# A change to a kernel

A Trainium2 kernel in Tile. Each change is traced through the code before it is run; then its result is given, and at the end why.

## The inputs

From the reference program:

~~~python
D_MODEL = 2048
BATCH = 1
SEQ = 256
DEPTH = 1
BRANCH_WIDTH = 1024
N_BRANCH = 3
DIL_PAIRS = ((128, 1), (512, 4), (2048, 16))
N_DIL_GROUPS = 3
A_HEADS = 8
A_HEAD_DIM = 128
HY_BANDS = 16
HY_EMB_DIM = 1 + 2 * HY_BANDS
HY_FFN = 64
HY_ORDER = 2
HY_SHORT = 3
HY_TARGET = 1e-2
HY_FAST_PCT = 0.3
HY_SLOW_PCT = 1.5
C_HEADS = 8
C_QK_DIM = 64
C_V_DIM = 128
Q_BLOCK = 128
N_BUCKETS = 32
REL_MAX_DIST = 1024
N_BIAS_HEADS = N_DIL_GROUPS * A_HEADS + C_HEADS
NORM_EPS = 1e-6
NEG = -1e30
A_QKV_COLS = N_DIL_GROUPS * 3 * A_HEADS * A_HEAD_DIM
B_IN_COLS = (HY_ORDER + 1) * BRANCH_WIDTH
C_QKV_COLS = 2 * 2 * C_HEADS * C_QK_DIM + C_HEADS * C_V_DIM
MERGE_COLS = N_BRANCH * D_MODEL
COL_SIZES = (A_QKV_COLS, BRANCH_WIDTH, B_IN_COLS, BRANCH_WIDTH, C_QKV_COLS, BRANCH_WIDTH, MERGE_COLS)
IN_COLS = int(sum(COL_SIZES))
SPLITS = [int(s) for s in np.cumsum(COL_SIZES)[:-1]]
kernel_name = "hybrid_dilated_hyena_diffattn_encoder"
_drawn_inputs = setup_inputs
def setup_inputs(seed: int = 0) -> dict:
    key = jax.random.key(seed)
    ks = jax.random.split(key, 20)
    f32 = jnp.float32
    nrm = lambda k, shape, s: jax.random.normal(k, shape, f32) * s
    return {
        "x": nrm(ks[0], (BATCH, SEQ, D_MODEL), 1.0),
        "norm_g": 1.0 + nrm(ks[1], (DEPTH, D_MODEL), 0.02),
        "final_g": 1.0 + nrm(ks[2], (D_MODEL,), 0.02),
        "w_in": nrm(ks[3], (DEPTH, D_MODEL, IN_COLS), D_MODEL ** -0.5),
        "merge_b": nrm(ks[4], (DEPTH, N_BRANCH, D_MODEL), 0.02),
        "rel_bias": nrm(ks[5], (N_BUCKETS, N_BIAS_HEADS), 0.2),
        "hy_conv": nrm(ks[6], (DEPTH, HY_SHORT, B_IN_COLS), HY_SHORT ** -0.5),
        "hy_w1": nrm(ks[7], (DEPTH, HY_EMB_DIM, HY_FFN), HY_EMB_DIM ** -0.5),
        "hy_b1": nrm(ks[8], (DEPTH, HY_FFN), 0.1),
        "hy_freq": 1.0 + nrm(ks[9], (DEPTH, 2, HY_FFN), 0.05),
        "hy_w2": nrm(ks[10], (DEPTH, HY_FFN, HY_FFN), HY_FFN ** -0.5),
        "hy_b2": nrm(ks[11], (DEPTH, HY_FFN), 0.1),
        "hy_w3": nrm(ks[12], (DEPTH, HY_FFN, HY_ORDER * 2 * BRANCH_WIDTH), 0.05 * HY_FFN ** -0.5),
        "hy_skip": nrm(ks[13], (DEPTH, HY_ORDER, BRANCH_WIDTH), 0.5),
        "diff_lam": nrm(ks[14], (DEPTH, 4, C_QK_DIM), 0.1),
        "diff_g": 1.0 + nrm(ks[15], (DEPTH, C_V_DIM), 0.02),
        "w_proj": nrm(ks[16], (DEPTH, N_BRANCH, BRANCH_WIDTH, D_MODEL), BRANCH_WIDTH ** -0.5),
        "w_out": nrm(ks[17], (DEPTH, D_MODEL, D_MODEL), D_MODEL ** -0.5),
    }
def setup_inputs(seed=0):
    import zlib
    import numpy as np
    out = dict(_drawn_inputs(seed))
    spreads = {}
    factors = {'norm_g': 4.696,
     'final_g': 7.653,
     'merge_b': 8.0,
     'hy_b1': 8.0,
     'hy_freq': 8.0,
     'hy_b2': 8.0,
     'diff_g': 64.0,
     'rel_bias': 3.768}
    for name, (base, spread) in spreads.items():
        noise = np.random.default_rng([zlib.crc32(name.encode()), seed]).standard_normal(out[name].shape)
        drawn = base * np.exp(spread * noise) if base else spread * noise
        out[name] = __import__('jax').numpy.asarray(drawn.astype(out[name].dtype))
    for name, factor in factors.items():
        out[name] = (out[name] * factor).astype(out[name].dtype)
    return out
~~~

## The kernel

This version passes the check below. Parts that the changes do not touch are left out, as marked.

~~~python
import math
from contextlib import ExitStack
import numpy as np
import concourse.bass as bass
import concourse.tile as tile
from concourse import mybir
from concourse._compat import with_exitstack
F32 = mybir.dt.float32
F32R = mybir.dt.float32r
AF = mybir.ActivationFunctionType
OP = mybir.AluOpType
S = 256
D = 2048
KT = 16
BW = 1024
HEADS = 8
NEG = 1e30
EPS = 1e-6
PSUM = bass.MemoryType.PSUM
DRAM = bass.MemoryType.DRAM
TWO_PI = 2.0 * math.pi
MAGIC = 12582912.0
# ... lines 23 to 25 left out
PI_CLAMP = 3.1415925
def _plan():
    cols_a_gate, cols_b, cols_b_gate = 9216, 10240, 13312
    cols_c, cols_c_gate, cols_m = 14336, 17408, 18432
    units = []
    b = lambda kind, c, **k: units.append(dict(kind=kind, lay="b", c=c, **k))
    def a(kind, cols, n, src="w_in", **k):
        nk = 2048 // n
        for t in range(KT // nk):
            units.append(dict(kind=kind, lay="a", cols=cols, n=n, nk=nk, t=t, src=src,
                              last=(t == KT // nk - 1), **k))
    for br, c0 in ((0, cols_a_gate), (1, cols_b_gate)):
        for i in range(8):
            b("gate", c0 + 128 * i, br=br, i=i)
    for qd in range(4):
        for s in range(3):
            for ct in range(2):
                b("conv", cols_b + s * BW + qd * 256 + ct * 128, s=s, qd=qd, ct=ct)
        h0 = 2 * qd
        vc = lambda g, h: g * 3072 + 2048 + h * 128
        a("av", [vc(0, h0), vc(0, h0 + 1), vc(1, h0), vc(1, h0 + 1)], 512, pair=qd, off=0)
        a("av", [vc(2, h0), vc(2, h0 + 1)], 256, pair=qd, off=512)
        for h in (h0, h0 + 1):
            for g in range(3):
                for s in range(2):
                    b("aqk", g * 3072 + s * 1024 + h * 128, h=h, g=g, s=s)
    for i in range(8):
        b("gate", cols_c_gate + 128 * i, br=2, i=i)
    for half in range(2):
        a("cv", [cols_c + 2048 + (4 * half + j) * 128 for j in range(4)], 512, half=half)
        for h in range(4 * half, 4 * half + 4):
            for s in range(2):
                b("cqk", cols_c + s * 1024 + h * 128, h=h, s=s)
    for n in range(3):
        for dp in range(8):
            for j in range(2):
                b("merge", cols_m + n * D + (2 * dp + j) * 128, n=n, d=2 * dp + j)
            units.append(dict(kind="proj", lay="p", n=n, dp=dp))
    for ch in range(4):
        a("out", [ch * 512 + 128 * j for j in range(4)], 512, src="w_out", ch=ch)
    return units
UNITS = _plan()
NU = len(UNITS)
def _stream(w_in, w_proj, w_out):
    ws = np.empty((NU, 128, 2048), w_in.dtype)
    wi = w_in.reshape(KT, 128, -1)
    wo = w_out.reshape(KT, 128, -1)
    wp = w_proj.reshape(3, 8, 128, D)
    for i, u in enumerate(UNITS):
        if u["lay"] == "b":
            ws[i].reshape(128, KT, 128)[:] = wi[:, :, u["c"]:u["c"] + 128].transpose(1, 0, 2)
        elif u["lay"] == "a":
            src = wi if u["src"] == "w_in" else wo
            dst = ws[i].reshape(128, u["nk"], u["n"])
            for j, c in enumerate(u["cols"]):
                dst[:, :, 128 * j:128 * j + 128] = \
                    src[u["t"] * u["nk"]:(u["t"] + 1) * u["nk"], :, c:c + 128].transpose(1, 0, 2)
        else:
            dst = ws[i].reshape(128, 2, 8, 128)
            for j in range(2):
                c = (2 * u["dp"] + j) * 128
                dst[:, j] = wp[u["n"], :, :, c:c + 128].transpose(1, 0, 2)
    return ws
def _order():
    return np.concatenate([np.arange(0, S, 2), np.arange(1, S, 2)])
def _bucket(rel):
    rel = np.asarray(rel)
    nb, me = 16, 8
    n = np.abs(rel)
    nf = np.maximum(n, 1).astype(np.float64)
    large = me + np.floor(np.log(nf / me) / math.log(1024 / me) * (nb - me) + 1e-9).astype(np.int64)
    large = np.minimum(large, nb - 1)
    return (rel > 0) * nb + np.where(n < me, n, large)
def _constants():
    c = {}
    m = np.arange(256) - 127
    d = np.clip(np.concatenate([2 * m - 1, 2 * m, 2 * m + 1]), -255, 255)
    oh = np.zeros((35, 768), np.float32)
    oh[_bucket(d), np.arange(768)] = -1.0
    oh[32] = np.where(np.abs(d) <= 64, 0.0, NEG)
    oh[33] = np.where(d % 4 == 0, 0.0, NEG)
    oh[34] = np.where(d % 16 == 0, 0.0, NEG)
    c["onehot"] = oh
    ind = np.zeros((3, 32), np.float32)
    for g in range(3):
        ind[g, 8 * g:8 * g + 8] = 1.0
    c["tabl"] = ind
    i = np.arange(128)[:, None].astype(np.float64)
    w = 2 * np.pi * (np.arange(128)[None] + 0.5) / 512
# ... lines 115 to 117 left out
    L = S
# ... lines 119 to 125 left out
    c["decay"] = np.ascontiguousarray(
        decay.reshape(2, 128, 4, 256).transpose(2, 1, 0, 3)).astype(np.float32)
    c["ident"] = np.eye(128, dtype=np.float32)
    return c
@with_exitstack
def trunk_kernel(ctx: ExitStack, tc: tile.TileContext, A, out, dbg=None):
    nc = tc.nc
    ctx.enter_context(tc.manual_schedule())
    base = ctx.enter_context(tc.tile_pool(name="base", bufs=1))
    psum = ctx.enter_context(tc.tile_pool(name="psum", bufs=1, space=PSUM))
    dram = ctx.enter_context(tc.tile_pool(name="dram", bufs=1, space=DRAM))
    phase = {}
    raw, hl, acc_of = {}, {}, {}
    def load(i):
        if i < NU:
            raw[i] = base.tile([128, 2048], F32, name=f"raw{i}", tag="raw", bufs=3)
            n = 2 if i < 3 else 1
            for h in range(n):
                c = slice(2048 // n * h, 2048 // n * (h + 1))
                nc.sync.dma_start(raw[i][:, c], A["ws"][i][:, c])
    def split_half(i, h):
        if i >= NU:
            return
        t = base.tile([128, 2, 1024], F32R, name=f"hl{i}_{h}", tag="hl", bufs=4)
        hl[i, h] = t
        src = raw[i][:, 1024 * h:1024 * h + 1024]
        nc.scalar.copy(t[:, 0], src)
        nc.vector.tensor_tensor(t[:, 1], src, t[:, 0].bitcast(F32), op=OP.subtract)
    def k1(name):
        return base.tile([128, 256], F32, name=name, tag="k1", bufs=8)
    def slab(name, shape, dt=F32):
        return base.tile(shape, dt, name=name, tag="slab", bufs=14)
    def k4(name, shape, dt=F32):
        return phase["ab"].tile(shape, dt, name=name, tag="k4", bufs=6)
    ab_ctx = ExitStack()
    phase["ab"] = ab_ctx.enter_context(tc.tile_pool(name="ab", bufs=1))
    ones = base.tile([128, 128], F32, name="ones")
    nc.vector.memset(ones, 1.0)
    eps = base.tile([128, 1], F32, name="eps")
    nc.vector.memset(eps, EPS)
    warm = base.tile([128, 1], F32, name="warm")
    norm_g = base.tile([128, KT], F32, name="norm_g")
    nc.scalar.dma_start(norm_g, A["norm_g"])
    raw[0] = base.tile([128, 2048], F32, name="raw0", tag="raw", bufs=3)
    xt = []
    for c in range(4):
        t = k4(f"xt{c}", [128, 4, 256])
        nc.sync.dma_start(t, A["xT"][:, 4 * c:4 * c + 4, :])
        xt.append(t)
        if c in (0, 2):
            h = slice(512 * c, 512 * c + 1024)
            nc.sync.dma_start(raw[0][:, h], A["ws"][0][:, h])
    for i in (1, 2):
        load(i)
    nc.scalar.activation(warm, eps, AF.Sqrt)
    def const(name, shape, eng=None, tag=None):
        if tag:
            t = base.tile(shape, F32, name=name, tag="k1", bufs=8)
        else:
            t = base.tile(shape, F32, name=name)
        (eng or nc.gpsimd).dma_start(t, A[name])
        return t
    oh = slab("oh", [35, 768])
    nc.gpsimd.dma_start(oh, A["onehot"])
    tabl = const("tabl", [35, 32])
    wps = psum.tile([128, 128], F32, name="wps", tag="pa")
    def warm_up(n):
        for j in range(n):
            nc.tensor.matmul(wps, ones, ones, start=j == 0, stop=j == n - 1)
    warm_up(18)
    ps_strip = psum.tile([32, 2, 512], F32, name="ps_strip", tag="pb")
    for j in range(2):
        nc.tensor.matmul(ps_strip[:, j, 0:384], tabl, oh[:, 384 * j:384 * j + 384], start=True, stop=True)
    warm_up(4)
    sq = [k4(f"sq{j}", [128, 4, 256]) for j in range(2)]
    sq += [slab(f"sq{j}", [128, 4, 256]) for j in (2, 3)]
    for c in range(4):
        nc.gpsimd.tensor_tensor(sq[c], xt[c], xt[c], op=OP.mult)
    for c in (0, 2):
        nc.gpsimd.tensor_tensor(sq[c], sq[c], sq[c + 1], op=OP.add)
    w1 = const("w1", [33, 128], tag="k1")
    zT = const("zT", [33, 256], tag="k1")
    fparam = const("fparam", [128, 4])
    w2 = const("w2", [64, 128], tag="k1")
    dft = slab("dft", [128, 4, 128])
    nc.gpsimd.dma_start(dft, A["dft"])
    idft = const("idft", [128, 4, 128])
    ident = const("ident", [128, 128])
    convw = const("convw", [128, 24, 3])
    merge_b = const("merge_b", [128, 48])
    diff_g = const("diff_g", [128, 1])
    convraw = []
    for j in range(2):
        t = base.tile([128, 260], F32, name=f"convraw{j}")
        nc.vector.memset(t[:, 0:1], 0.0)
        nc.vector.memset(t[:, 258:260], 0.0)
        convraw.append(t)
    xg = []
    for c in range(4):
        for k in range(4):
            if k % 2 == 0:
                t = slab(f"xg{c}_{k}", [128, 2, 512], F32R)
                xg.append(t)
            g = norm_g[:, 4 * c + k:4 * c + k + 1]
            o = t[:, k % 2]
            nc.scalar.activation(o[:, 0:256], xt[c][:, k], AF.Copy, scale=g)
            nc.vector.scalar_tensor_tensor(o[:, 256:512], xt[c][:, k], g, o[:, 0:256].bitcast(F32),
                                           op0=OP.mult, op1=OP.subtract)
        if c % 2 == 0:
            split_half(0, c // 2)
    hT = base.tile([128, KT, 512], F32R, name="hT")
    rstd = base.tile([128, 256], F32, name="rstd")
    def stats_sum():
        for a, b in ((sq[0], sq[2]), (sq[0][:, 0:2], sq[0][:, 2:4]), (sq[0][:, 0], sq[0][:, 1])):
            nc.vector.tensor_tensor(a, a, b, op=OP.add)
        return sq[0][:, 0]
    def stats_rstd(tot):
        pst = psum.tile([128, 256], F32, name="pst", tag="pa")
        nc.tensor.matmul(pst, ones, tot, start=True, stop=True)
        std = k1("std")
        nc.scalar.activation(std, pst, AF.Sqrt, scale=1.0 / D, bias=eps)
        nc.vector.reciprocal(rstd, std)
    def t_norm():
        t = {}
        for c in range(10):
            if c >= 2:
                j = c - 2
                hi, lo = hT[:, 2 * j:2 * j + 2, 0:256], hT[:, 2 * j:2 * j + 2, 256:512]
                nc.vector.tensor_tensor(lo, t[j], hi.bitcast(F32), op=OP.subtract)
            if 1 <= c < 9:
                j = c - 1
                nc.scalar.copy(hT[:, 2 * j:2 * j + 2, 0:256], t[j])
            if c < 8:
                t[c] = k4(f"hf{c}", [128, 2, 256])
                for k in range(2):
                    nc.vector.scalar_tensor_tensor(t[c][:, k], xt[c // 2][:, 2 * (c % 2) + k],
                                                   norm_g[:, 2 * c + k:2 * c + k + 1], rstd,
                                                   op0=OP.mult, op1=OP.mult)
            yield
    strips = dram.tile([32, 3, 256], F32, name="strips")
    def t_strips():
        st = k4("strip_sb", [32, 2, 384])
        nc.scalar.copy(st, ps_strip[:, :, 0:384])
        nc.gpsimd.dma_start(strips.rearrange("h s m -> h (s m)"), st.rearrange("h a m -> h (a m)"))
        yield
    hidHL = base.tile([128, 256], F32R, name="hidHL")
    dftHL = base.tile([128, 2, 4, 128], F32R, name="dftHL")
    idftHL = base.tile([128, 2, 4, 128], F32R, name="idftHL")
    def sine(ps, j, name):
        arg = k1(name + "a")
        nc.vector.tensor_scalar(arg, ps, fparam[:, 2 * j:2 * j + 1], fparam[:, 2 * j + 1:2 * j + 2],
                                op0=OP.add, op1=OP.mult)
        kk = k1(name + "k")
        nc.vector.tensor_scalar(kk, arg, 1.0 / TWO_PI, MAGIC, op0=OP.mult, op1=OP.add)
        nc.vector.tensor_scalar(kk, kk, MAGIC, None, op0=OP.subtract)
        for cst in (_C1, _C2, _C3):
            nc.vector.scalar_tensor_tensor(arg, kk, -cst, arg, op0=OP.mult, op1=OP.add)
        nc.vector.tensor_scalar(arg, arg, PI_CLAMP, -PI_CLAMP, op0=OP.min, op1=OP.max)
        yield
        o = k1(name + "s")
        nc.scalar.activation(o, arg, AF.Sin)
        return o
    def t_hidden():
        ps = psum.tile([128, 256], F32, name="ps_h1", tag="pb")
        nc.tensor.matmul(ps, w1, zT, start=True, stop=True)
        h1 = yield from sine(ps, 0, "h1")
        yield
        ps = psum.tile([128, 256], F32, name="ps_h2", tag="pb")
        nc.tensor.matmul(ps, w2, h1[0:64], start=True, stop=True)
        h2 = yield from sine(ps, 1, "h2")
        nc.scalar.copy(hidHL, h2)
        nc.vector.tensor_tensor(hidHL[64:128], h2[64:128], hidHL[64:128].bitcast(F32), op=OP.subtract)
        yield
        nc.scalar.copy(dftHL[:, 0], dft)
        nc.vector.tensor_tensor(dftHL[:, 1], dft, dftHL[:, 0].bitcast(F32), op=OP.subtract)
        nc.scalar.copy(idftHL[:, 0], idft)
        nc.vector.tensor_tensor(idftHL[:, 1], idft, idftHL[:, 0].bitcast(F32), op=OP.subtract)
        yield
    def mm3(o, lh, ll, rh, rl, start, stop):
        nc.tensor.matmul(o, lh, rh, start=start, stop=False)
        nc.tensor.matmul(o, lh, rl, start=False, stop=False)
        nc.tensor.matmul(o, ll, rh, start=False, stop=stop)
    def split2(x, nm):
        hi = slab(nm + "hi", [128, 2, 2, 256], F32R)
        lo = slab(nm + "lo", [128, 2, 2, 256], F32R)
        nc.scalar.copy(hi, x)
        nc.vector.tensor_tensor(lo, x, hi.bitcast(F32), op=OP.subtract)
        return hi, lo
    def forward(xh, xl, zname):
        ps = psum.tile([128, 2, 2, 256], F32, name="ps_f" + zname, tag="pb")
        for par in range(2):
            for f in range(2):
                mm3(ps[:, par, f], dftHL[:, 0, 2 * par + f], dftHL[:, 1, 2 * par + f],
                    xh(par, f), xl(par, f), True, True)
        ev = phase["ab"].tile([128, 2, 256], F32, name="ev" + zname, tag="ev", bufs=1)
        nc.scalar.copy(ev, ps[:, 0])
        z = k4(zname, [128, 2, 2, 256])
        nc.vector.tensor_tensor(z[:, :, 0], ev, ps[:, 1], op=OP.add)
        nc.vector.tensor_tensor(z[:, :, 1], ev, ps[:, 1], op=OP.subtract)
        return z
    decay = {}
    G = {}
    def filt_load(qd, o):
        w3 = k4(f"w3_{qd}_{o}", [128, 2, 256])
        nc.gpsimd.dma_start(w3, A["w3"][qd, o])
        sk = k1(f"sk{qd}_{o}")
        nc.gpsimd.dma_start(sk[0:1], A["skip"][o:o + 1, 256 * qd:256 * qd + 256])
        if o == 0:
            dc = phase["ab"].tile([128, 2, 256], F32, name=f"dc{qd}", tag="dc", bufs=1)
            nc.gpsimd.dma_start(dc, A["decay"][qd])
            decay[qd] = dc
        return w3, sk
    def t_filter(qd, o):
# ... lines 339 to 348 left out
        ps = psum.tile([128, 2, 2, 256], F32, name=f"ps_ef{qd}_{o}", tag="pb")
# ... lines 350 to 362 left out
    U = {}
    def spectra(z, g, nm):
        p1 = z
        p2 = k4("p2" + nm, [128, 2, 2, 256])
        nc.vector.tensor_tensor(p2, z, g[:, ::-1], op=OP.mult)
        nc.vector.tensor_tensor(p1, z, g, op=OP.mult)
        yield
        nc.vector.tensor_tensor(p1[:, 0], p1[:, 0], p1[:, 1], op=OP.subtract)
        nc.vector.tensor_tensor(p1[:, 1], p2[:, 0], p2[:, 1], op=OP.add)
        nc.vector.tensor_tensor(p2[:, 0], p1[:, :, 0], p1[:, :, 1], op=OP.add)
        nc.vector.tensor_tensor(p2[:, 1], p1[:, :, 0], p1[:, :, 1], op=OP.subtract)
        yield
        return p2
    def t_hyena(qd):
        yield
        ps = psum.tile([128, 2, 2, 256], F32, name=f"ps_t{qd}", tag="pb")
# ... lines 379 to 386 left out
        x1 = phase["ab"].tile([128, 2, 256], F32, name=f"x1_{qd}", tag="x1", bufs=1)
# ... lines 388 to 394 left out
        ps = psum.tile([128, 2, 256], F32, name=f"ps_i{qd}", tag="pb")
# ... lines 396 to 409 left out
        ps = psum.tile([128, 2, 256], F32, name=f"ps_o{qd}", tag="pb")
# ... lines 411 to 419 left out
    QK, V = {}, {}
# ... lines 421 to 423 left out
    ABIAS = {}
    def load_abias(h):
        t = phase["ab"].tile([128, 6, 128], F32, name=f"ab{h}", tag="ab", bufs=2)
        nc.gpsimd.dma_start(t[:, 0:3], toeplitz(h, 0, 3))
        nc.gpsimd.dma_start(t[:, 3:5], toeplitz(8 + h, 1, 2, 8 * 768))
        ABIAS[h] = t
    def t_attn_a(h):
# ... lines 431 to 433 left out
        lg = psum.tile([128, 2, 512], F32, name=f"lg{h}", tag="pa")
# ... lines 435 to 439 left out
        P = k4(f"P{h}", [128, 2, 512])
        mx = base.tile([128, 2], F32, name=f"mx{h}", tag="mx", bufs=2)
        sm = base.tile([128, 2], F32, name=f"sm{h}", tag="sm", bufs=2)
# ... lines 443 to 454 left out
        rc = base.tile([128, 2], F32, name=f"rc{h}", tag="rc", bufs=2)
# ... lines 456 to 461 left out
        pt = psum.tile([128, 8, 128], F32, name=f"pt{h}", tag="pa")
# ... lines 463 to 475 left out
        av = psum.tile([128, 2, 128], F32, name=f"av{h}", tag="pa")
# ... lines 477 to 486 left out
    CBIAS = {}
    def load_cbias(h):
        t = phase["c"].tile([128, 3, 128], F32, name=f"cb{h}", tag="cb", bufs=2)
        nc.gpsimd.dma_start(t, toeplitz(24 + h, 0, 3))
        CBIAS[h] = t
    nlam = base.tile([128, 1], F32, name="nlam")
    def lam_init():
# ... lines 494 to 500 left out
        e = base.tile([128, 2], F32, name="lam_e")
# ... lines 502 to 505 left out
    def t_attn_c(h):
        qk, v, cb = QK["c", h], V["c", h // 4], CBIAS[h]
        v0 = 128 * (h % 4)
        lg = psum.tile([128, 2, 2, 256], F32, name=f"clg{h}", tag="pa")
# ... lines 510 to 514 left out
        P = phase["c"].tile([128, 2, 2, 256], F32, name=f"cP{h}", tag="cP", bufs=1)
        mx = base.tile([128, 4], F32, name=f"cmx{h}", tag="cmx", bufs=2)
        sm = base.tile([128, 4], F32, name=f"csm{h}", tag="csm", bufs=2)
# ... lines 518 to 526 left out
        rc = base.tile([128, 2, 2], F32, name=f"crc{h}", tag="crc", bufs=2)
        nc.vector.reciprocal(rc, sm.rearrange("p (a b) -> p a b", a=2))
        nc.vector.tensor_tensor(rc[:, :, 1], rc[:, :, 1], nlam.to_broadcast([128, 2]), op=OP.mult)
        for qt in range(2):
            nc.vector.tensor_scalar(P[:, qt, 0], P[:, qt, 0], rc[:, qt, 0:1], None, op0=OP.mult)
            nc.vector.scalar_tensor_tensor(P[:, qt, 0], P[:, qt, 1], rc[:, qt, 1:2], P[:, qt, 0],
                                           op0=OP.mult, op1=OP.add)
        if h + 2 < HEADS:
            load_cbias(h + 2)
        yield "late"
        pt = psum.tile([128, 2, 256], F32, name=f"cpt{h}", tag="pa")
        for kt in range(2):
            for qt in range(2):
                nc.tensor.transpose(pt[:, kt, 128 * qt:128 * qt + 128],
                                    P[:, qt, 0, 128 * kt:128 * kt + 128], ident)
        PT = phase["c"].tile([128, 2, 2, 256], F32R, name=f"cPT{h}", tag="cPT", bufs=1)
        nc.scalar.copy(PT[:, 0], pt)
        nc.vector.tensor_tensor(PT[:, 1], pt, PT[:, 0].bitcast(F32), op=OP.subtract)
        yield "late"
        av = psum.tile([128, 2, 128], F32, name=f"cav{h}", tag="pa")
# ... lines 547 to 552 left out
    CO = {}
    def t_cnorm():
        co = CO["o"]
        ms = base.tile([128, 16], F32, name="ms")
        ps = psum.tile([128, 16], F32, name="ps_ms", tag="pb")
        prev = None
        for hp in range(5):
            if prev is not None:
                for j in range(4):
                    c = 4 * (hp - 1) + j
                    nc.tensor.matmul(ps[:, c:c + 1], prev[:, j // 2, 128 * (j % 2):128 * (j % 2) + 128],
                                     ones[:, 0:1], start=True, stop=True)
            if hp < 4:
                prev = phase["c"].tile([128, 2, 256], F32, name=f"csq{hp}", tag="qkc", bufs=3)
                nc.scalar.activation(prev, co[:, 2 * hp:2 * hp + 2], AF.Square)
                yield
        nc.scalar.activation(ms, ps, AF.Sqrt, scale=1.0 / 128, bias=eps)
        nc.vector.reciprocal(ms, ms)
        nc.vector.tensor_scalar(ms, ms, 1.0 - (0.8 - 0.6 * math.exp(0.0)), None, op0=OP.mult)
        yield
        for j in range(2):
            pb = psum.tile([128, 8, 128], F32, name=f"ps_bc{j}", tag="pb")
            for c in range(8):
                cc = 8 * j + c
                nc.tensor.transpose(pb[:, c], ms[:, cc:cc + 1].to_broadcast([128, 128]), ident)
            b = br[2][j].rearrange("p h i -> p (h i)")
            cj = co[:, 4 * j:4 * j + 4].rearrange("p h i -> p (h i)")
# ... lines 580 to 582 left out
    BHL = {}
    def t_bsplit(n, alloc):
        tiles = []
        for j in range(4):
            t = alloc(f"bhl{n}_{j}", [128, 2, 512], F32R)
            src = br[n][j // 2][:, 2 * (j % 2):2 * (j % 2) + 2]
            nc.scalar.copy(t[:, :, 0:256], src)
            nc.vector.tensor_tensor(t[:, :, 256:512], src, t[:, :, 0:256].bitcast(F32), op=OP.subtract)
            tiles.append(t)
            BHL[n] = tiles
            yield
    def slab2(name, shape, dt=F32):
        return phase["n"].tile(shape, dt, name=name, tag="slab2", bufs=6)
    br = [[], [], []]
    y = []
    yHL = []
    sg = {}
    xres = []
    fin = {}
    acc_a = {}
    def new_acc(i, j=0):
        t = psum.tile([128, 512], F32, name=f"acc{i}_{j}", tag="acc", bufs=4)
        return t
    def mm_unit(i, h, ms=(0, 1)):
        u = UNITS[i]
        t = hl[i, h]
        if u["lay"] in "bp":
            if u["lay"] == "p":
                acc = acc_of[i, h] = new_acc(i, h)
                ks, first, last = range(8), True, True
            else:
                if h == 0:
                    acc_of[i] = new_acc(i)
                acc = acc_of[i]
                ks, first, last = range(8 * h, 8 * h + 8), h == 0, h == 1
            for j, kt in enumerate(ks):
                if u["lay"] == "p":
                    m = BHL[u["n"]][kt // 2][:, kt % 2]
                elif i < i_conv:
                    m = xg[kt // 2][:, kt % 2]
                else:
                    m = hT[:, kt]
                nc.tensor.matmul(acc, t[:, 0, 128 * j:128 * j + 128], m,
                                 start=first and j == 0, stop=False)
                nc.tensor.matmul(acc[:, 0:256], t[:, 1, 128 * j:128 * j + 128], m[:, 0:256],
                                 start=False, stop=last and j == 7)
        else:
            n, nk = u["n"], u["nk"]
            if u["t"] == 0 and h == 0 and 0 in ms:
                acc_a["cur"] = [new_acc(i, m) for m in range(2)]
            acc = acc_a["cur"]
            for j in range(nk // 2):
                kt = u["t"] * nk + h * (nk // 2) + j
                src = yHL[kt // 2][:, kt % 2] if u["kind"] == "out" else hT[:, kt]
                wh, wl = t[:, 0, n * j:n * j + n], t[:, 1, n * j:n * j + n]
                for m in ms:
                    xh, xl = src[:, 128 * m:128 * m + 128], src[:, 256 + 128 * m:384 + 128 * m]
                    o = acc[m][:, 0:n]
                    nc.tensor.matmul(o, xh, wh, start=kt == 0, stop=False)
                    nc.tensor.matmul(o, xh, wl, start=False, stop=False)
                    nc.tensor.matmul(o, xl, wh, start=False, stop=kt == KT - 1)
            acc_of[i] = acc
    def half_b(acc, nm, scale=1.0):
        t = base.tile([128, 256], F32, name="eb" + nm, tag="eb", bufs=2)
        if scale == 1.0:
            nc.scalar.copy(t, acc[:, 256:512])
        else:
            nc.scalar.mul(t, acc[:, 256:512], scale)
        return t
    def summed(acc, nm, dst, scale=1.0):
        eb = half_b(acc, nm, scale)
        if scale == 1.0:
            nc.vector.tensor_tensor(dst, acc[:, 0:256], eb, op=OP.add)
        else:
            nc.vector.scalar_tensor_tensor(dst, acc[:, 0:256], scale, eb, op0=OP.mult, op1=OP.add)
    tasks = {"a": [], "b": []}
    queued = []
    place = {"a": None, "b": None}
    def ev_gate(i, u):
        if u["i"] % 4 == 0:
            br[u["br"]].append(slab(f"br{u['br']}_{u['i']}", [128, 4, 256]))
        d = br[u["br"]][u["i"] // 4][:, u["i"] % 4]
        summed(acc_of[i], f"{i}", d)
        if i < i_conv:
            nc.vector.tensor_tensor(d, d, rstd, op=OP.mult)
        yield
        nc.scalar.activation(d, d, AF.Silu)
    def ev_conv(i, u):
        eb = half_b(acc_of[i], f"{i}")
        cr = convraw[i % 2]
        ct = u["s"] * 8 + u["qd"] * 2 + u["ct"]
        v129 = cr[:, 1:259].rearrange("p (a b) -> p a b", a=2)[:, ::-1, 0:128]
        v130 = cr.rearrange("p (a b) -> p a b", a=2)
        p2 = lambda x: x.rearrange("p (a b) -> p a b", a=2)
        nc.vector.tensor_tensor(v129, p2(acc_of[i][:, 0:256]), p2(eb), op=OP.add)
        yield
        uu = k1(f"u{i}")
        nc.scalar.activation(p2(uu), v129, AF.Copy, scale=convw[:, ct, 1:2])
        yield
        nc.vector.scalar_tensor_tensor(p2(uu), v130[:, :, 0:128], convw[:, ct, 0:1], p2(uu),
                                       op0=OP.mult, op1=OP.add)
        nc.vector.scalar_tensor_tensor(p2(uu), v130[:, :, 1:129], convw[:, ct, 2:3], p2(uu),
                                       op0=OP.mult, op1=OP.add)
# ... lines 686 to 696 left out
        acc = acc_of[i]
# ... lines 698 to 711 left out
    def ev_aqk(i, u):
# ... lines 713 to 726 left out
        if g == 2 and sd == 1:
            tasks["a"].append(t_attn_a(h))
    def put_q(i, d, scale):
        rev = lambda x: x.rearrange("p (a i) -> p a i", a=2)[:, :, ::-1]
        p2 = lambda x: x.rearrange("p (a i) -> p a i", a=2)
        eb = half_b(acc_of[i], f"{i}", scale)
        nc.vector.scalar_tensor_tensor(rev(d), p2(acc_of[i][:, 0:256]), scale, p2(eb),
                                       op0=OP.mult, op1=OP.add)
    def ev_cv(i, u):
        if not u["last"]:
            return
        vh, vl = V["c", u["half"]] = [slab(f"cv{u['half']}_{j}", [128, 2, 512], F32R) for j in range(2)]
        acc = acc_of[i]
        for m in range(2):
            nc.scalar.copy(vh[:, m], acc[m])
            nc.vector.tensor_tensor(vl[:, m], acc[m], vh[:, m].bitcast(F32), op=OP.subtract)
            yield
    def ev_cqk(i, u):
# ... lines 745 to 747 left out
        if u["s"] == 0:
            qk = QK["c", h] = phase["c"].tile([128, 6, 256], F32R, name=f"qkc{h}", tag="qkc", bufs=3)
# ... lines 750 to 772 left out
    def ev_merge(i, u):
        sg[u["n"], u["d"]] = k1(f"mg{i}")
        summed(acc_of[i], f"{i}", sg[u["n"], u["d"]])
        yield
        if u["n"]:
            sigmoid(u["n"], u["d"])
    def sigmoid(n, d):
        nc.scalar.activation(sg[n, d], sg[n, d], AF.Sigmoid, bias=merge_b[:, 16 * n + d:16 * n + d + 1])
    def ev_proj(i, u):
# ... lines 782 to 787 left out
        for j in range(2):
# ... lines 789 to 797 left out
            if n == 2:
# ... lines 799 to 801 left out
                nc.scalar.copy(o[:, 0:256], yd)
                nc.vector.tensor_tensor(o[:, 256:512], yd, o[:, 0:256].bitcast(F32), op=OP.subtract)
            yield
    def add_out(i, ch, m):
        c = 512 * (ch % 2)
        x = xres[m][ch // 2][:, c:c + 512]
        nc.vector.tensor_tensor(x, acc_of[i][m], x, op=OP.add)
        nc.scalar.activation(fin["sq"], x, AF.Square, accum_out=fin["ss"][m][:, ch:ch + 1])
        nc.vector.tensor_tensor(x, x, fin["g"][ch // 2][:, c:c + 512], op=OP.mult)
    def ev_out(i, u):
        if not u["last"]:
            return
        for m in range(2):
            add_out(i, u["ch"], m)
            yield
    EV = dict(gate=ev_gate, conv=ev_conv, av=ev_av, aqk=ev_aqk, cv=ev_cv, cqk=ev_cqk,
              merge=ev_merge, proj=ev_proj, out=ev_out)
    def step(q):
        while tasks[q]:
            try:
                place[q] = next(tasks[q][0])
                return
            except StopIteration:
                tasks[q].pop(0)
        place[q] = None
    def drain(q):
        while tasks[q]:
            step(q)
    tasks["b"] += [t_strips(), t_norm(), t_hidden(), t_filter(0, 0)]
    first = {}
    for i, u in enumerate(UNITS):
        first.setdefault((u["kind"], u.get("br"), u.get("n") if u["kind"] in ("merge",) else None), i)
    i_conv = first["conv", None, None]
    i_cgate = first["gate", 2, None]
# ... lines 836 to 839 left out
    for i in range(NU):
# ... lines 841 to 843 left out
        if i == i_c:
# ... lines 845 to 847 left out
            phase["c"] = c_ctx.enter_context(tc.tile_pool(name="c", bufs=1))
            CO["o"] = phase["c"].tile([128, 8, 256], F32, name="co")
            for h in range(2):
                load_cbias(h)
            lam_init()
            tasks["b"].append(t_bsplit(0, slab))
        if i == i_n[0] + 18:
            drain("a")
            c_ctx.close()
            phase["n"] = n_ctx.enter_context(tc.tile_pool(name="n", bufs=1))
            tasks["b"].append(t_bsplit(1, slab2))
        if i == i_n[1] + 10:
            tasks["b"].append(t_bsplit(2, slab))
        if i == i_out:
            for m in range(2):
                xres.append([])
                for j in range(2):
                    t = slab2(f"xres{m}_{j}", [128, 1024])
                    nc.gpsimd.dma_start(t, A["x"][m][:, 1024 * j:1024 * j + 1024])
                    xres[m].append(t)
                fin.setdefault("ss", []).append(base.tile([128, 4], F32, name=f"ss{m}"))
            fin["g"] = []
            for j in range(2):
                t = slab(f"fing{j}", [128, 1024])
                nc.gpsimd.dma_start(t, bass.AP(tensor=A["final_g"].tensor,
                                               offset=A["final_g"].offset + 1024 * j,
                                               ap=[[0, 128], [1, 1024]]))
                fin["g"].append(t)
            fin["sq"] = phase["n"].tile([128, 512], F32, name="fsq")
            nc.scalar.activation(fin["sq"][:, 0:1], eps, AF.Sqrt)
        if i < 3:
            evs = []
        elif i < 5:
            evs = [2 * (i - 3), 2 * (i - 3) + 1]
        else:
            evs = [i - 1]
        evs = [EV[UNITS[e]["kind"]](e, UNITS[e]) for e in evs]
        for e in evs:
            next(e, None)
        split_half(i + 1, 0)
        for e in evs:
            next(e, None)
        split_half(i + 1, 1)
        for e in evs:
            for _ in e:
                pass
        load(i + 3)
        if i >= NU - 2:
            continue
        mm_unit(i, 0)
        if i == 2:
            stats_rstd(total_sq)
        late = [q for q in "ab" if place[q] == "late"]
        if i > 2:
            for q in "ab":
                if q not in late:
                    step(q)
        mm_unit(i, 1)
        for q in late:
            step(q)
        for q, t in queued:
            tasks[q].append(t)
        del queued[:]
        if i == 1:
            total_sq = stats_sum()
    for m in range(2):
        st = base.tile([128, 4], F32, name=f"st{m}")
        nc.vector.tensor_reduce(st[:, 0:1], fin["ss"][m][:, 0:3], axis=mybir.AxisListType.X, op=OP.add)
        nc.vector.tensor_scalar(st[:, 0:1], st[:, 0:1], 1.0 / D, EPS, op0=OP.mult, op1=OP.add)
        for i in (NU - 2, NU - 1):
            for h in range(2):
                mm_unit(i, h, (m,))
        o0, o1 = xres[m]
        for j in range(2):
            c = slice(512 + 256 * j, 768 + 256 * j)
            nc.vector.tensor_tensor(o1[:, c], acc_of[NU - 1][m][:, 256 * j:256 * j + 256], o1[:, c], op=OP.add)
        nc.scalar.activation(fin["sq"][:, 0:256], o1[:, 512:768], AF.Square, accum_out=st[:, 1:2])
        nc.vector.scalar_tensor_tensor(fin["sq"][:, 256:512], o1[:, 768:1024], 1.0, o1[:, 768:1024],
                                       op0=OP.mult, op1=OP.mult, accum_out=st[:, 2:3])
        nc.vector.tensor_tensor(st[:, 3:4], st[:, 1:2], st[:, 2:3], op=OP.add)
        nc.scalar.activation(st[:, 3:4], st[:, 3:4], AF.Sqrt, scale=1.0 / D, bias=st[:, 0:1])
        rs = st[:, 3:4]
        nc.vector.reciprocal(rs, rs)
        nc.scalar.activation(o0[:, 0:512], o0[:, 0:512], AF.Copy, scale=rs)
        nc.scalar.activation(o0[:, 512:896], o0[:, 512:896], AF.Copy, scale=rs)
        nc.vector.tensor_scalar(o1[:, 0:512], o1[:, 0:512], rs, None, op0=OP.mult)
        nc.sync.dma_start(out[m][:, 1024:1536], o1[:, 0:512])
        nc.vector.tensor_scalar(o0[:, 896:1024], o0[:, 896:1024], rs, None, op0=OP.mult)
        nc.vector.scalar_tensor_tensor(o1[:, 512:1024], o1[:, 512:1024], rs, fin["g"][1][:, 512:1024],
                                       op0=OP.mult, op1=OP.mult)
        nc.scalar.dma_start(out[m][:, 0:512], o0[:, 0:512])
        nc.sync.dma_start(out[m][:, 512:1024], o0[:, 512:1024])
        nc.scalar.dma_start(out[m][:, 1536:2048], o1[:, 512:1024])
    n_ctx.close()
def _arrays(x, norm_g, final_g, w_in, merge_b, rel_bias, hy_conv, hy_w1, hy_b1, hy_freq, hy_w2, hy_b2,
            hy_w3, hy_skip, diff_lam, diff_g, w_proj, w_out):
    a = _constants()
    pi = _order()
    x2 = x[0]
    a["ws"] = _stream(w_in[0], w_proj[0], w_out[0])
    a["xT"] = x2[pi].T.reshape(KT, 128, S).transpose(1, 0, 2)
    a["x"] = x2[pi].reshape(2, 128, D)
    a["norm_g"] = norm_g[0].reshape(KT, 128).T
    a["final_g"] = final_g
    a["merge_b"] = merge_b[0].reshape(48, 128).T
    a["tabl"] = np.concatenate([rel_bias, a["tabl"]], 0)
    a["convw"] = hy_conv[0].reshape(3, 24, 128).transpose(2, 1, 0)
    a["w1"] = np.concatenate([hy_w1[0]] * 2, 1)
    a["w2"] = np.concatenate([hy_w2[0]] * 2, 1)
    fp = np.stack([hy_b1[0], hy_freq[0, 0], hy_b2[0], hy_freq[0, 1]], 1)
    a["fparam"] = np.concatenate([fp, fp], 0)
    w3 = hy_w3[0].reshape(64, 2, 2, 4, 256).transpose(3, 1, 0, 2, 4)
    a["w3"] = np.concatenate([w3, w3], 2)
    a["skip"] = hy_skip[0]
    a["lamp"] = diff_lam[0]
    a["diff_g"] = diff_g[0].reshape(128, 1)
    return {k: np.ascontiguousarray(v) for k, v in a.items()}
def kernel(**inputs):
    import concourse.bacc as bacc
    from concourse.bass_utils import run_bass_kernel_spmd
    arrays = _arrays(**{k: np.asarray(v) for k, v in inputs.items()})
    nc = bacc.Bacc("TRN2", target_bir_lowering=False, num_devices=1)
    aps, feed = {}, {}
    for k, v in arrays.items():
        aps[k] = nc.dram_tensor(f"in_{k}", v.shape, mybir.dt.from_np(v.dtype), kind="ExternalInput").ap()
        feed[f"in_{k}"] = v
    o = nc.dram_tensor("out_0", (S, D), F32, kind="ExternalOutput").ap()
# ... lines 975 to 977 left out
    r = run_bass_kernel_spmd(nc, [feed], core_ids=[0])
    return r.results[0]["out_0"].reshape(1, S, D)
~~~

## The check

Each version is built for the chip and then run in the instruction-level simulator with its race detector on. The run must end, and the outputs must be finite and agree with the reference within bounds. A version can fail by a data race, a semaphore race, a deadlock, NaN or inf, wrong values, a read of memory that it has not written, or a refusal by the build. The simulator fills memory that was never written with NaN and refuses most reads of bytes that still belong to an earlier tile. Tile gives a tile its slot at its first write; tiles of one tag take their slots in the order in which the code first writes them, while other ready work may be reordered; a deadlock over slots is found when the kernel is built.

## Change 1, to the kernel above

~~~diff
--- before.py
+++ after.py
@@ -66,12 +66,20 @@
     return units
 UNITS = _plan()
 NU = len(UNITS)
+NS = 4
 def _stream(w_in, w_proj, w_out):
     ws = np.empty((NU, 128, 2048), w_in.dtype)
     wi = w_in.reshape(KT, 128, -1)
     wo = w_out.reshape(KT, 128, -1)
     wp = w_proj.reshape(3, 8, 128, D)
+    for q in range(NS):
+        dst = ws[q].reshape(128, NS, 4, 128)
+        for j in range(NS):
+            c = UNITS[j]["c"]
+            dst[:, j] = wi[4 * q:4 * q + 4, :, c:c + 128].transpose(1, 0, 2)
     for i, u in enumerate(UNITS):
+        if i < NS:
+            continue
         if u["lay"] == "b":
             ws[i].reshape(128, KT, 128)[:] = wi[:, :, u["c"]:u["c"] + 128].transpose(1, 0, 2)
         elif u["lay"] == "a":
@@ -139,18 +147,20 @@
     def load(i):
         if i < NU:
             raw[i] = base.tile([128, 2048], F32, name=f"raw{i}", tag="raw", bufs=3)
-            n = 2 if i < 3 else 1
+            n = 2 if i < NS else 1
             for h in range(n):
                 c = slice(2048 // n * h, 2048 // n * (h + 1))
                 nc.sync.dma_start(raw[i][:, c], A["ws"][i][:, c])
-    def split_half(i, h):
-        if i >= NU:
-            return
-        t = base.tile([128, 2, 1024], F32R, name=f"hl{i}_{h}", tag="hl", bufs=4)
-        hl[i, h] = t
-        src = raw[i][:, 1024 * h:1024 * h + 1024]
+    def split_part(i, h, c):
+        if (i, h) not in hl:
+            hl[i, h] = base.tile([128, 2, 1024], F32R, name=f"hl{i}_{h}", tag="hl", bufs=4)
+        t = hl[i, h][:, :, c]
+        src = raw[i][:, 1024 * h:1024 * h + 1024][:, c]
         nc.scalar.copy(t[:, 0], src)
         nc.vector.tensor_tensor(t[:, 1], src, t[:, 0].bitcast(F32), op=OP.subtract)
+    def split_half(i, h):
+        if i < NU:
+            split_part(i, h, slice(0, 1024))
     def k1(name):
         return base.tile([128, 256], F32, name=name, tag="k1", bufs=8)
     def slab(name, shape, dt=F32):
@@ -165,18 +175,20 @@
     nc.vector.memset(eps, EPS)
     warm = base.tile([128, 1], F32, name="warm")
     norm_g = base.tile([128, KT], F32, name="norm_g")
-    nc.scalar.dma_start(norm_g, A["norm_g"])
+    nc.sync.dma_start(norm_g, A["norm_g"])
     raw[0] = base.tile([128, 2048], F32, name="raw0", tag="raw", bufs=3)
-    xt = []
-    for c in range(4):
-        t = k4(f"xt{c}", [128, 4, 256])
-        nc.sync.dma_start(t, A["xT"][:, 4 * c:4 * c + 4, :])
-        xt.append(t)
-        if c in (0, 2):
-            h = slice(512 * c, 512 * c + 1024)
-            nc.sync.dma_start(raw[0][:, h], A["ws"][0][:, h])
+    xt = [k4(f"xt{c}", [128, 4, 256]) for c in range(4)]
+    def load_x(c, k0=0, k1=4):
+        nc.sync.dma_start(xt[c][:, k0:k1], A["xT"][:, 4 * c + k0:4 * c + k1, :])
+    for j in range(2):
+        load_x(0, 2 * j, 2 * j + 2)
+        c = slice(512 * j, 512 * j + 512)
+        nc.sync.dma_start(raw[0][:, c], A["ws"][0][:, c])
+    nc.sync.dma_start(raw[0][:, 1024:2048], A["ws"][0][:, 1024:2048])
     for i in (1, 2):
+        load_x(i)
         load(i)
+    load_x(3)
     nc.scalar.activation(warm, eps, AF.Sqrt)
     def const(name, shape, eng=None, tag=None):
         if tag:
@@ -185,24 +197,18 @@
             t = base.tile(shape, F32, name=name)
         (eng or nc.gpsimd).dma_start(t, A[name])
         return t
+    ident = const("ident", [128, 128])
     oh = slab("oh", [35, 768])
     nc.gpsimd.dma_start(oh, A["onehot"])
     tabl = const("tabl", [35, 32])
     wps = psum.tile([128, 128], F32, name="wps", tag="pa")
-    def warm_up(n):
-        for j in range(n):
-            nc.tensor.matmul(wps, ones, ones, start=j == 0, stop=j == n - 1)
-    warm_up(18)
+    for j in range(16):
+        nc.tensor.matmul(wps, ones, ones, start=j == 0, stop=j == 15)
     ps_strip = psum.tile([32, 2, 512], F32, name="ps_strip", tag="pb")
-    for j in range(2):
-        nc.tensor.matmul(ps_strip[:, j, 0:384], tabl, oh[:, 384 * j:384 * j + 384], start=True, stop=True)
-    warm_up(4)
-    sq = [k4(f"sq{j}", [128, 4, 256]) for j in range(2)]
-    sq += [slab(f"sq{j}", [128, 4, 256]) for j in (2, 3)]
-    for c in range(4):
-        nc.gpsimd.tensor_tensor(sq[c], xt[c], xt[c], op=OP.mult)
-    for c in (0, 2):
-        nc.gpsimd.tensor_tensor(sq[c], sq[c], sq[c + 1], op=OP.add)
+    def strip_products():
+        for j in range(2):
+            nc.tensor.matmul(ps_strip[:, j, 0:384], tabl, oh[:, 384 * j:384 * j + 384],
+                             start=True, stop=True)
     w1 = const("w1", [33, 128], tag="k1")
     zT = const("zT", [33, 256], tag="k1")
     fparam = const("fparam", [128, 4])
@@ -210,7 +216,6 @@
     dft = slab("dft", [128, 4, 128])
     nc.gpsimd.dma_start(dft, A["dft"])
     idft = const("idft", [128, 4, 128])
-    ident = const("ident", [128, 128])
     convw = const("convw", [128, 24, 3])
     merge_b = const("merge_b", [128, 48])
     diff_g = const("diff_g", [128, 1])
@@ -220,28 +225,35 @@
         nc.vector.memset(t[:, 0:1], 0.0)
         nc.vector.memset(t[:, 258:260], 0.0)
         convraw.append(t)
-    xg = []
-    for c in range(4):
-        for k in range(4):
-            if k % 2 == 0:
-                t = slab(f"xg{c}_{k}", [128, 2, 512], F32R)
-                xg.append(t)
-            g = norm_g[:, 4 * c + k:4 * c + k + 1]
-            o = t[:, k % 2]
-            nc.scalar.activation(o[:, 0:256], xt[c][:, k], AF.Copy, scale=g)
-            nc.vector.scalar_tensor_tensor(o[:, 256:512], xt[c][:, k], g, o[:, 0:256].bitcast(F32),
-                                           op0=OP.mult, op1=OP.subtract)
-        if c % 2 == 0:
-            split_half(0, c // 2)
+    xg = [slab(f"xg{j}", [128, 2, 512], F32R) for j in range(8)]
+    def split_x(k):
+        g = norm_g[:, k:k + 1]
+        o = xg[k // 2][:, k % 2]
+        x = xt[k // 4][:, k % 4]
+        nc.scalar.activation(o[:, 0:256], x, AF.Copy, scale=g)
+        nc.vector.scalar_tensor_tensor(o[:, 256:512], x, g, o[:, 0:256].bitcast(F32),
+                                       op0=OP.mult, op1=OP.subtract)
+    split_x(0)
+    split_part(0, 0, slice(0, 512))
+    for k in (1, 2, 3):
+        split_x(k)
+    split_part(0, 0, slice(512, 1024))
+    split_half(0, 1)
     hT = base.tile([128, KT, 512], F32R, name="hT")
     rstd = base.tile([128, 256], F32, name="rstd")
-    def stats_sum():
-        for a, b in ((sq[0], sq[2]), (sq[0][:, 0:2], sq[0][:, 2:4]), (sq[0][:, 0], sq[0][:, 1])):
-            nc.vector.tensor_tensor(a, a, b, op=OP.add)
-        return sq[0][:, 0]
-    def stats_rstd(tot):
+    sq = base.tile([128, 2, 2], F32, name="sq")
+    tok = {}
+    def stats_load(j):
+        tok[j] = k4(f"tok{j}", [128, 1024])
+        nc.sync.dma_start(tok[j], A["x"][j // 2][:, 1024 * (j % 2):1024 * (j % 2) + 1024])
+    def stats_square(j):
+        nc.scalar.activation(tok[j], tok[j], AF.Square, accum_out=sq[:, j // 2, j % 2:j % 2 + 1])
+    def stats_rstd():
+        tot = base.tile([128, 2], F32, name="tot")
+        nc.vector.tensor_tensor(tot, sq[:, :, 0], sq[:, :, 1], op=OP.add)
         pst = psum.tile([128, 256], F32, name="pst", tag="pa")
-        nc.tensor.matmul(pst, ones, tot, start=True, stop=True)
+        for m in range(2):
+            nc.tensor.transpose(pst[:, 128 * m:128 * m + 128], tot[:, m:m + 1].to_broadcast([128, 128]), ident)
         std = k1("std")
         nc.scalar.activation(std, pst, AF.Sqrt, scale=1.0 / D, bias=eps)
         nc.vector.reciprocal(rstd, std)
@@ -606,7 +618,18 @@
     def mm_unit(i, h, ms=(0, 1)):
         u = UNITS[i]
         t = hl[i, h]
-        if u["lay"] in "bp":
+        if i < NS:
+            for j in (2 * h, 2 * h + 1):
+                if i == 0:
+                    acc_of[j] = new_acc(j)
+                acc = acc_of[j]
+                for k in range(4):
+                    c = slice(512 * (j % 2) + 128 * k, 512 * (j % 2) + 128 * k + 128)
+                    m = xg[2 * i + k // 2][:, k % 2]
+                    nc.tensor.matmul(acc, t[:, 0, c], m, start=i == 0 and k == 0, stop=False)
+                    nc.tensor.matmul(acc[:, 0:256], t[:, 1, c], m[:, 0:256],
+                                     start=False, stop=i == NS - 1 and k == 3)
+        elif u["lay"] in "bp":
             if u["lay"] == "p":
                 acc = acc_of[i, h] = new_acc(i, h)
                 ks, first, last = range(8), True, True
@@ -875,15 +898,20 @@
                 fin["g"].append(t)
             fin["sq"] = phase["n"].tile([128, 512], F32, name="fsq")
             nc.scalar.activation(fin["sq"][:, 0:1], eps, AF.Sqrt)
-        if i < 3:
+        if i < NS:
             evs = []
-        elif i < 5:
-            evs = [2 * (i - 3), 2 * (i - 3) + 1]
+        elif i == NS:
+            evs = [0, 1]
+        elif i == NS + 1:
+            evs = [2, 3, 4]
         else:
             evs = [i - 1]
         evs = [EV[UNITS[e]["kind"]](e, UNITS[e]) for e in evs]
         for e in evs:
             next(e, None)
+        if i < NS - 1:
+            for k in range(4 * i + 4, 4 * i + 8):
+                split_x(k)
         split_half(i + 1, 0)
         for e in evs:
             next(e, None)
@@ -892,13 +920,21 @@
             for _ in e:
                 pass
         load(i + 3)
+        if i in (0, 1):
+            stats_load(2 * i)
+            stats_load(2 * i + 1)
+        if i in (2, 3):
+            stats_square(2 * i - 4)
+            stats_square(2 * i - 3)
         if i >= NU - 2:
             continue
+        if i == NS:
+            stats_rstd()
         mm_unit(i, 0)
-        if i == 2:
-            stats_rstd(total_sq)
+        if i == 1:
+            strip_products()
         late = [q for q in "ab" if place[q] == "late"]
-        if i > 2:
+        if i > NS - 1:
             for q in "ab":
                 if q not in late:
                     step(q)
@@ -908,8 +944,6 @@
         for q, t in queued:
             tasks[q].append(t)
         del queued[:]
-        if i == 1:
-            total_sq = stats_sum()
     for m in range(2):
         st = base.tile([128, 4], F32, name=f"st{m}")
         nc.vector.tensor_reduce(st[:, 0:1], fin["ss"][m][:, 0:3], axis=mybir.AxisListType.X, op=OP.add)
~~~

### Trace

1. The hunks, in the diff's order.
   - `NS = 4`; `_stream` repacks `ws[0..3]` as four k-quarters of units 0 to 3.
   - `load` uses two DMAs for i < 4. `split_part` is added, with tag hl.
   - `norm_g` moves to sync; the `xt` loads and raw0 pieces are reordered (tags k4, raw).
   - `ident` is loaded earlier. The warm-up becomes 16 matmuls in `wps` (tag pa), and `strip_products` is deferred (tag pb). The gpsimd squares in `sq0..3` go.
   - `xg` becomes a list of eight slabs, filled by `split_x(k)`.
   - The statistics now use `tok0..3` (k4, `[128, 1024]`), `sq` `[128, 2, 2]`, `tot` `[128, 2]`, and two transposes into `pst` (pa), then `std` and `rstd`.
   - `mm_unit` gets a branch for i < 4 with four acc tiles open together.
   - The loop gets new `evs`, `split_x` calls, stats calls, a `stats_rstd()` call at i == 4 and `strip_products()` at i == 1. The step threshold moves from i > 2 to i > 3. The old `total_sq` lines go.

2. Stream layout. `_plan` emits 16 gate units first, so `UNITS[0..3]` all have `c`. `ws[q]` viewed as (128, 4, 4, 128) puts unit j, k-tile 4q+k, at column 512j + 128k. In `mm_unit(i, h)`, j is 2h or 2h+1, and the slice within the half is 512*(j%2) + 128k. For h = 1, j = 3, k = 2 that is 768 in the half, 1792 overall, and 512*3 + 256 = 1792. The moving operand `xg[2*i + k//2][:, k%2]` is k-tile 4i+k. The layouts agree.

3. Are the `xg` tiles written in time? Before the loop, k = 0..3. Trip 0 writes 4..7, trip 1 writes 8..11 and trip 2 writes 12..15 under `if i < NS - 1`. Trip 3's matmuls read xg6 and xg7, filled in trip 2. `xt[c]` is loaded whole: c = 0 in two pieces, then 1, 2 and 3. Every element has a writer first.

4. Splits of unit 0. `split_part(0, 0, slice(0, 512))` makes the hl tile, and the second call for 512..1024 finds it in `hl`. `split_half(0, 1)` reads raw0 1024..2047, which one DMA wrote. At trip i the live hl tiles are two of unit i and two of unit i+1, which equals bufs=4. This closes.

5. PSUM accumulation. Do four groups open together clear each other's bits? `new_acc` gives `[128, 512]` F32, 2048 bytes, one bank each, with four bufs. The Trainium skill's PSUM page says `first_mm` clears the whole 2 KiB bank on the written quadrants. Here `start` is set once per bank, at i == 0, k == 0, by a 512-column matmul. The next matmuls add into the same bank, the lo products into columns 0..255. No other group shares the bank, so the sums stand. At trip 4 `new_acc(4)` needs acc0's slot; its readers in `evs = [0, 1]` are written earlier in that trip. At trip 5 the events for 2, 3 and 4 also precede `new_acc(5)`.

6. Slots of k4, bufs=6. xt0..3 take four and stay live, because `t_norm` reads them later. tok0 and tok1 take the other two in trip 0. tok2 is first written in trip 1, while tok0's last reader `stats_square(0)` stands in trip 2. Is that a cycle? `stats_square(0)` is on ScalarE. Ahead of it are `split_x(12..15)` and the splits of unit 3, which need xt3 and raw3. raw3 is loaded in trip 0, ahead of tok0 on sync; raw4 is loaded in trip 1 before tok2. The hl slots for unit 3 come from unit 1, freed by trip 1's matmuls, which need xg and hl, and for the strip products between them `tabl` and `oh`. Nothing on that chain waits for tok2. The tok2 DMA can wait for tok0's release and then go. How `manual_schedule` treats a first write standing before the release is not printed, but the dependencies themselves hold no cycle.

7. Statistics arithmetic. `A["x"]` is `x2[pi]` reshaped (2, 128, D). tok j covers rows j//2 and columns 1024*(j%2). The accumulators land at `sq[:, m, half]`, and all four are written by trip 3: i = 2 gives 0 and 1, i = 3 gives 2 and 3. `tot` adds the halves. Transposing `tot[:, m:m+1]` broadcast to 128 columns leaves every output partition with tot along the free axis, in the order that `xT` uses. `ident` was loaded before the loop. The outputs share one bank but nothing accumulates. `pst` reuses tag pa after `wps`. The operands are SBUF for TensorE with a PSUM output, which is legal.

8. Deferred strips. `ps_strip` is written at trip 1 and read by `t_strips`, which first runs under `if i > NS - 1`, at trip 4. `tabl` and `oh` are loaded earlier. `ps_h1`, also tag pb, comes later through `t_hidden`. This closes.

9. Readers of `rstd`. It is `base.tile([128, 256])`, and its only printed writer is `nc.vector.reciprocal(rstd, std)` in `stats_rstd`. The old loop called that at i == 2, and the first events ran at i == 3. Run the new loop:
   - Trips 0 to 3: `evs = []`, no call of `stats_rstd`.
   - Trip 4: `evs = [0, 1]`. The generators are `ev_gate(0)` and `ev_gate(1)`.
   - `next(e, None)` runs `summed(acc_of[i], ...)` and then `if i < i_conv: nc.vector.tensor_tensor(d, d, rstd, op=OP.mult)`, before the first `yield`.
   
   `i_conv` is 16, so the multiply is emitted for both units. Only afterwards, past `load(i + 3)`, the squares test and the `NU - 2` test, comes `if i == NS: stats_rstd()`.

10. Could a dependency turn this order round? Tile tracks accesses in the order in which the code makes them. The multiply is therefore a read of `rstd` with no earlier write, and the later reciprocal becomes a write after that read. Moreover both are VectorE instructions, with the multiplies first in the code. Could left-out lines write `rstd` sooner? The gap at the head of the loop is not changed by the diff, and in the passing code the first call was the printed one at i == 2. Neither `k1` nor `tot` shares that tile's storage. So units 0 and 1 are multiplied by bytes nobody has written.

11. Remaining readers. Events 2 and 3 and `t_norm` run after the call in trip 4: `t_norm` is stepped from `step("b")` later in that trip, and events 2 to 4 come in trip 5. They would see valid data. The three events at trip 5 each take an eb tile (bufs=2), read in full within `summed` before the next generator starts, so no slot problem arises there.

12. Weighing. The stream repack, the shared accumulation and the k4 reuse close, the last with some doubt about the builder. The certain fault is the first `rstd` read in trip 4, ahead of its only write, on every schedule that keeps program dependencies. It should show as a read of unwritten memory. Any NaN in `br[0][0]` would be only its consequence.

Verdict before the run: it reads memory that it has not written, or goes out of bounds (chance of passing: 3 in 100).

### Result

The version read memory that it had not written, or went out of bounds.

~~~text
RuntimeError: Attempt to read data for sbuf tensor rstd_168 (id: 42) accessed memory that's uninitialized
~~~

## Trying a fix

Steps 9 and 10 found this fault: `rstd_168` in the message is the tile named `rstd`, and the read is the gate multiply of trip 4. A repair must emit `stats_rstd()` before the first `next(e, None)` of that trip, after the squares of trip 3.

~~~diff
--- before.py
+++ after.py
@@ -902,4 +902,5 @@
             evs = []
         elif i == NS:
+            stats_rstd()
             evs = [0, 1]
         elif i == NS + 1:
@@ -929,6 +930,4 @@
         if i >= NU - 2:
             continue
-        if i == NS:
-            stats_rstd()
         mm_unit(i, 0)
         if i == 1:
~~~

All four `stats_square` calls stand in trips 2 and 3, so the moved call has its inputs, and the reciprocal now precedes every read of `rstd`. The two transposes keep their place between the matmuls of units 3 and 4. `std` needs one k1 slot with three other printed k1 tiles ahead of it. What remains is a hidden second fault, perhaps in left-out lines, since background tasks now start one trip later; `t_norm` still finishes in trip 14, before `i_conv`. Chance of passing: 88 in 100.

The patched version passed the check.

The pass confirms that an earlier call in trip 4 suffices (the patched version was not run on a chip). The patch cures the fault: the reciprocal now writes `rstd` ahead of both multiplies. It keeps every other part of the change, but in trip 4 the first eviction instructions of units 0 and 1 now stand behind the statistics on ScalarE and VectorE. The printed lines show no second place to mend.

## Why change 1 failed

What a VectorE multiply reads must be written before it is read, a rule that comes from the stated check. In the kernel before the change, `stats_rstd(total_sq)` at i == 2 stood one trip ahead of the first events at i == 3. A chip would be harmed too (not run): the gates of units 0 and 1 would be scaled by leftover SBUF bytes, since no wait can supply a value computed later.

The trace in hindsight. The forecast before the run was right. Step 9 decided it, by setting the multiply in `ev_gate` against the later call within the same trip, and step 10 closed the escape by reordering.

Step 6 left open how the builder treats tok2's first write standing before tok0's last read. The message came from a simulated read, so the build found no slot deadlock, and the patched version keeps that arrangement and passes. Its pass also leaves the repacked stream and the shared accumulation of steps 2 and 5 unfaulted in the simulator. Step 10 touched left-out loop lines but argued from the printed call. Step 11 is false where it has `t_norm` stepped in trip 4: the single `step("b")` of that trip runs `t_strips` to its `yield` and returns, so `t_norm` starts in trip 5. Its reads of `rstd` come after the call either way. Step 12 named no second fault, and the patched version's run showed none.

To carry over. When a change moves the call that produces a shared tile within a software-pipelined loop, compare its place with the point where the tile's first read is emitted, within the trip as well as by trip number.
